# A change to a kernel

A Trainium2 kernel in raw Bass. Each change is traced through the code before it is run; then its result is given, and at the end why.

## The inputs

From the reference program:

~~~python
D_MODEL = 1024
BATCH = 1
SEQ = 1024
DEPTH = 1
D_MIX = D_MODEL
SSM_WIDTH = D_MIX // 2
SSM_GROUP = 16
SSM_GROUPS = SSM_WIDTH // SSM_GROUP
SSM_STATE = 64
MLA_HEADS = 4
QK_NOPE = 128
QK_ROPE = 64
QK_DIM = QK_NOPE + QK_ROPE
V_HEAD = 128
MLA_WIDTH = MLA_HEADS * V_HEAD
Q_LORA = 256
KV_LORA = 128
PLE_DIM = 256
ROPE_THETA = 10000.0
Q_BLOCK = 128
LN_EPS = 1e-5
RMS_EPS = 1e-6
DT_MIN = 1e-3
DT_MAX = 1e-1
MAX_POS_OFFSET = 4096
DEEPNORM_ALPHA = (2 * DEPTH) ** 0.25
DEEPNORM_BETA = (8 * DEPTH) ** -0.25
IN_SPLITS = (SSM_WIDTH, SSM_WIDTH, Q_LORA, KV_LORA, QK_ROPE, MLA_WIDTH)
D_IN = sum(IN_SPLITS)
IN_SPLIT_POINTS = tuple(int(v) for v in np.cumsum(IN_SPLITS)[:-1])
GRID_W = 64
HEAD_DIM = 64
N_HEADS_DIL = 8
N_HEADS_NA = 8
WIDTH_DIL = N_HEADS_DIL * HEAD_DIM
WIDTH_NA = N_HEADS_NA * HEAD_DIM
DIL_PATTERNS = ((128, 1), (512, 4), (2048, 16))
QUERY_BLOCK = 64
NA_ROWS_MAX = 8
NA_COLS = 16
T5_BUCKETS = 32
T5_MAX_DISTANCE = 1024
D_FF = 2816
CONV_WIDTH = 3
def setup_inputs(seed=0):
    out = dict(first_inputs(seed))
    for name, value in second_inputs(seed + 1).items():
        if name != "x":
            out[name + "_2"] = value
    return out
def setup_inputs(seed=0):
    import zlib
    import numpy as np
    out = dict(_drawn_inputs(seed))
    spreads = {}
    factors = {'a_re': 64.0,
     'a_im': 64.0,
     'log_dt': 64.0,
     'b_re': 64.0,
     'b_im': 64.0,
     'c_re': 64.0,
     'c_im': 64.0,
     'b_glu': 8.0,
     'q_norm_g': 8.0,
     'kv_norm_g': 8.0,
     'g_mix_2': 8.0,
     'g_ffn_2': 3.758,
     'conv_b_2': 8.0,
     'g_final_2': 2.704}
    for name, (base, spread) in spreads.items():
        noise = np.random.default_rng([zlib.crc32(name.encode()), seed]).standard_normal(out[name].shape)
        drawn = base * np.exp(spread * noise) if base else spread * noise
        out[name] = __import__('jax').numpy.asarray(drawn.astype(out[name].dtype))
    for name, factor in factors.items():
        out[name] = (out[name] * factor).astype(out[name].dtype)
    return out
~~~

## The kernel

This version passes the check below. Parts that the changes do not touch are left out, as marked.

~~~python
import math
from contextlib import ExitStack
import numpy as np
import concourse.bass as bass
from concourse import mybir
F32 = mybir.dt.float32
I32 = mybir.dt.int32
F32R = mybir.dt.float32r
ALU = mybir.AluOpType
ACT = mybir.ActivationFunctionType
P = 128
SEQ = 1024
D = 1024
FT = D // P
# ... lines 15 to 28 left out
N_UP = 22
# ... lines 30 to 50 left out
def program(nc, t, out):
    with ExitStack() as ctx:
        sems = {}
        def S(name):
            name = ONE_COUNT.get(name, (name, 0))[0]
            if name not in sems:
                sems[name] = ctx.enter_context(nc.semaphore(name))
            return sems[name]
# ... lines 59 to 70 left out
        ps = ctx.enter_context(nc.psum_tensor("ps", [P, 8, BANK], F32))
        def sb(name, cols, dt=F32):
            return ctx.enter_context(nc.sbuf_tensor(f"sb_{name}", [P, cols], dt))
        def page(a, n=1, off=0):
            return cols(a * PAGE + off, (a + n) * PAGE + off)
# ... lines 76 to 81 left out
        ones = sb("ones", P)
        rope_c = sb("rope_c", 2)
        eps = sb("eps", 2)
# ... lines 85 to 133 left out
        X2, X2_SUM = pages(42, FT), page(15)
# ... lines 135 to 165 left out
        HV, HV2, H4 = pages(24, FT), pages(20, FT), pages(16, 4)
# ... lines 167 to 231 left out
        relb, gains, zero = sb("relb", 8), sb("gains", 16), sb("zero", 1)
        na_min, na_sum, na_inv = sb("na_min", 8), sb("na_sum", 8), sb("na_inv", 8)
        values_dram = [nc.dram_tensor(f"values_{i}", (SEQ, 512), F32, kind="Internal").ap() for i in range(2)]
        dist_dram = nc.dram_tensor("bias_by_distance", (HEADS2, 1024), F32, kind="Internal").ap()
        conv = vec[:, VEC["conv_w"][0]:VEC["conv_w"][0] + 8 * N_UP]
        def pg(view, m):
            return view[:, m, :] if isinstance(m, int) else \
                view[:, bass.ds(m, 1), :].rearrange("p k t -> p (k t)")
        def one(view, m):
            return view[:, m:m + 1] if isinstance(m, int) else view[:, bass.ds(m, 1)]
        DVE_STEP = {n: i + 1 for i, n in enumerate((
# ... lines 243 to 249 stand in the diff
        def turned_at(k):
            return slice((k % 2) * BANK + k // 2 * P, (k % 2) * BANK + k // 2 * P + P)
        def odd_copies(items, j):
            return sum(it[2] > P for it in items[:j + 1])
        LAG = 1
        def steps_of(items, per_turn, turns):
            out_, left = [], list(range(len(turns)))
            for i in range(len(items)):
                out_.append(i)
                if left and i == (left[0] + 1) * per_turn + LAG + 2:
# ... lines 260 to 308 left out
        def attention_dve(dve, A, bufs, items, per_turn, turns, scale, before):
            SBUF, PTB = bufs
            n, step, used = len(items), 0, 0
            for what in steps_of(items, per_turn, turns):
# ... lines 313 to 325 left out
                if i < n:
                    bias, w = items[i][1:3]
# ... lines 328 to 331 left out
                    dve.tensor_tensor_reduce(SBUF[i % NSB][:, 0:w], pair[:, 0:w], bias, 1.0,
# ... lines 333 to 354 left out
        def attention_act(act, A, bufs, items, scale):
            SBUF, PTB = bufs
            n = len(items)
            for i in range(n + LAG):
                if i < n:
# ... lines 360 to 363 left out
                    act.activation(SBUF[i % NSB][:, 0:w], SBUF[i % NSB][:, 0:w], ACT.Exp,
                                   bias=stat[:, 4 + i % 4:5 + i % 4], scale=scale,
# ... lines 366 to 521 left out
        def dl_act(act, then):
            for u in range(DL_UNITS + DL_OUT + 1):
# ... lines 524 to 537 left out
                if u < DL_UNITS:
                    for i in range(2):
# ... lines 540 to 542 left out
                        act.activation(x, x, ACT.Exp, bias=na_min[:, k:k + 1], scale=-1.0,
# ... lines 544 to 592 left out
        def na_scores_act(act, u):
            if u < NA_UNITS:
                n = na_unit(u)[3]
                for i in range(2):
# ... lines 597 to 604 left out
                    act.activation(y, x, ACT.Exp, bias=na_min[:, k:k + 1], scale=-1.0,
# ... lines 606 to 712 left out
        NORMS = {"ln_emb": 8, "kv_norm": 1, "q_norm": 2, "ln_1": 8, "rms_mix": 8, "rms_ffn": 8, "final": 8}
        def tiles_to(N, k):
            names = list(NORMS)
            return sum(NORMS[x] for x in names[:names.index(N)]) + k
        def norms_to(N):
            return list(NORMS).index(N) + 1
        def centred_to(N, k):
            return (FT if N == "ln_1" else 0) + k
        def quarters(x):
            return x.rearrange("p (j t) -> p j t", j=4)
        SPREAD = ps[:, 4:8, 0:256]
        def sum_tiles(pe, bank, ones_, x, start, stop):
            for j in range(4):
                mm = pe.matmul(ps[32 * j:32 * j + 32, bank, 0:256], ones_[:, 0:32], x[:, 256 * j:256 * j + 256],
                               start=start, stop=stop)
            return mm
        def spread_tiles(pe, x, bank=4):
            for j in range(4):
                at = slice(32 * j, 32 * j + 32)
                mm = pe.matmul(ps[:, bank + j, 0:256], pick[at, :], x[at, :], start=True, stop=True)
            return mm
        def norm_pe(pe, N, kts, src, ones_, centered, T, ready=None, parts=FT):
            if centered:
                for k in range(parts):
                    ready(k)
                    mm = sum_tiles(pe, 0, ones_, src(k), k == 0, k == parts - 1)
                mm.then_inc(S("norm_mean"), 1)
                pe.wait_ge(S("norm_stat_read"), centred_to(N, FT) // FT)
                spread_tiles(pe, T[2][:, 0:256]).then_inc(S("norm_mean_spread"), 1)
            for k in range(kts):
                pe.wait_ge(S("norm_square"), tiles_to(N, k + 1))
                sum_tiles(pe, 2, ones_, T[k % 2], k == 0, k == kts - 1).then_inc(S("norm_square_used"), 1)
            pe.wait_ge(S("norm_rstd"), norms_to(N))
            spread_tiles(pe, T[2][:, 256:512]).then_inc(S("norm_spread"), 1)
# ... lines 747 to 750 left out
        def summed_to(N, k):
            return tiles_to("rms_ffn", 0) + (FT - ADDED["rms_ffn"]) * SUMMED.index(N) + k - ADDED[N] + 1
        def square_act(act, N, k, src, T):
            if k - 2 >= ADDED[N]:
                act.wait_ge(S("norm_square_used"), summed_to(N, k - 2))
            elif k >= 2:
                act.wait_ge(S("tile_added"), added_to(N, k - 2))
            act.activation(T[k % 2], src(k), ACT.Square).then_inc(S("norm_square"), 1)
        def square_dve(dve, N, k, T):
            if k == 0:
                return
            dve.wait_ge(S("norm_square"), squares_to(N, k + 1))
# ... lines 763 to 765 left out
        def sum_pe(pe, N, T):
            pe.wait_ge(S("tile_added"), added_to(N, ADDED[N] - 1))
            sum_tiles(pe, 0, ones[:], T[2], True, False)
            for k in range(ADDED[N], FT):
                pe.wait_ge(S("norm_square"), squares_to(N, k + 1))
                sum_tiles(pe, 0, ones[:], T[k % 2], False, k == FT - 1).then_inc(S("norm_square_used"), 1)
            pe.wait_ge(S("norm_rstd"), norms_to(N))
            spread_tiles(pe, T[2][:, 256:512]).then_inc(S("norm_spread"), 1)
# ... lines 774 to 782 left out
        def final_summed(i):
            return tiles_to("rms_ffn", 0) + FT - ADDED["rms_ffn"] + 1 + i
        def final_sum_pe(pe, i):
# ... lines 786 to 789 left out
            for q, x in enumerate(terms):
                if q:
                    pe.wait_ge(S("norm_square"), squares_to("final", 0) + 12 + q)
                for j in range(4):
                    mm = pe.matmul(FINAL_SUM[i][32 * j:32 * j + 32, :], ones[:, 0:32],
                                   x[:, P * j:P * j + P], start=q == 0, stop=q == len(terms) - 1)
            mm.then_inc(S("norm_square_used"), 1)
        def final_spread_pe(pe, i):
            pe.wait_ge(S("norm_rstd"), norms_to("final") + i)
# ... lines 799 to 801 left out
            mm.then_inc(S("norm_spread"), 1)
        def final_square_act(act, q):
# ... lines 804 to 807 left out
            act.activation(FINAL_SQUARES[q % 4], half_of(X4[:, k, :], h), ACT.Square).then_inc(S("norm_square"), 1)
        def final_add_dve(dve, q):
            h, first = FINAL_TILES[q][1], q in (1, 5)
            dve.wait_ge(S("norm_square"), squares_to("final", 0) + q + 1)
# ... lines 812 to 816 left out
        def final_root_act(act, i):
            act.wait_ge(S("norm_square_used"), final_summed(i))
            act.activation(FINAL_STD[i], FINAL_SUM[i], ACT.Sqrt, bias=eps[:, 1:2])\
                .then_inc(S("norm_std"), 1)
        def final_rstd_dve(dve, i):
            dve.wait_ge(S("norm_std"), norms_to("final") + i)
            dve.reciprocal(FINAL_STD[i], FINAL_STD[i]).then_inc(S("norm_rstd"), 1)
        def final_scale_dve(dve, i, k):
            dve.wait_ge(S("norm_spread"), norms_to("final") + i)
# ... lines 826 to 828 left out
        def root_act(act, N, T, epscol):
            act.wait_ge(S("norm_square_used"), summed_to(N, FT - 1))
            act.activation(T[2][:, 256:512], ps[:, 0, 0:256], ACT.Sqrt, bias=eps[:, epscol:epscol + 1])\
                .then_inc(S("norm_std"), 1)
        def squares_act(act, N, kts, src, epscol, centered, T):
            for k in range(kts):
                if centered:
                    act.wait_ge(S("norm_centred"), centred_to(N, k + 1))
                if k >= 2:
                    act.wait_ge(S("norm_square_used"), tiles_to(N, k - 1))
                act.activation(T[k % 2], src(k), ACT.Square).then_inc(S("norm_square"), 1)
            act.wait_ge(S("norm_square_used"), tiles_to(N, kts))
            act.activation(T[2][:, 256:512], ps[:, 2, 0:256], ACT.Sqrt, bias=eps[:, epscol:epscol + 1])\
                .then_inc(S("norm_std"), 1)
        def norm_act(act, N, kts, src, dst, gain, bias, epscol, centered, T):
            squares_act(act, N, kts, src, epscol, centered, T)
            for k in range(kts):
                act.wait_ge(S("norm_scaled"), tiles_to(N, k + 1))
                if bias is None:
                    act.activation(dst(k), dst(k), ACT.Copy, scale=gain(k)).then_inc(S("norm_ready"), 1)
                else:
                    act.activation(dst(k), dst(k), ACT.Identity, scale=gain(k), bias=bias(k))\
                        .then_inc(S("norm_ready"), 1)
        def norm_dve(dve, N, kts, src, dst, centered, T):
            rstd_dve(dve, N, kts, src, centered, T)
            for k in range(kts):
                dve.tensor_tensor(quarters(dst(k)), quarters(src(k)), SPREAD, ALU.mult).then_inc(S("norm_scaled"), 1)
        def rstd_dve(dve, N, kts, src, centered, T, between=None):
            if centered:
                dve.wait_ge(S("norm_mean"), centred_to(N, FT) // FT)
                dve.tensor_copy(T[2][:, 0:256], ps[:, 0, 0:256]).then_inc(S("norm_stat_read"), 1)
                dve.wait_ge(S("norm_mean_spread"), centred_to(N, FT) // FT)
                for k in range(kts):
                    dve.tensor_tensor(quarters(src(k)), quarters(src(k)), SPREAD, ALU.subtract)\
                        .then_inc(S("norm_centred"), 1)
            if between:
                between()
            dve.wait_ge(S("norm_std"), norms_to(N))
            dve.reciprocal(T[2][:, 256:512], T[2][:, 256:512]).then_inc(S("norm_rstd"), 1)
            dve.wait_ge(S("norm_spread"), norms_to(N))
        SUM_G2 = small[:, 0:256].rearrange("p (k n) -> p k n", k=FT)
# ... lines 870 to 876 stand in the diff
                   ("h", 3), ("y", 5), ("h", 4), ("y", 6), ("h", 5), ("y", 7), ("h", 6), ("h", 7)]
        def scaled_to(what):
            return tiles_to("ln_1", 0) + [x for x in MIX_DVE if x[0] in "zm" and x[1:] != "ean"].index(what) + 1
        def y_ready(k, what="y"):
            return tiles_to("ln_1", 0) + [x for x in MIX_ACT if x[0] in "yh"].index((what, k)) + 1
        def squares_to(N, k):
            return tiles_to(N, k) - (FT if N in SUMMED else 0)
        LATENT = ps[:, 5:7, :].rearrange("p b (h t) -> p (b h) t", h=2)
        def latent(i):
            return (CKV, "kv_norm", V("kv_norm_g", 0)) if i == 0 else (CQ[:, i - 1, :], "q_norm", V("q_norm_g", i - 1))
        def latent_sums_pe(pe, i):
            pe.wait_ge(S("norm_square"), tiles_to("kv_norm", i + 1))
# ... lines 889 to 892 left out
            mm.then_inc(S("norm_square_used"), 1)
        def latent_spread_pe(pe, N):
            pe.wait_ge(S("norm_rstd"), norms_to(N))
            if N == "q_norm":
                pe.wait_ge(S("norm_scaled"), tiles_to("kv_norm", 1))
# ... lines 898 to 905 left out
            mm.then_inc(S("norm_spread"), 1)
        def latent_square_act(act, i):
            act.activation(TEMPS_2[i], latent(i)[0], ACT.Square).then_inc(S("norm_square"), 1)
        def latent_root_act(act, N, i):
            act.wait_ge(S("norm_square_used"), tiles_to("kv_norm", i + 1))
            at = 256 if N == "q_norm" else 0
            act.activation(LATENT_ROOT[N], ps[:, 7, at:at + 256], ACT.Sqrt, bias=eps[:, 1:2]).then_inc(S("norm_std"), 1)
        def latent_gain_act(act, i):
            x, _, gain = latent(i)
            act.wait_ge(S("norm_scaled"), tiles_to("kv_norm", i + 1))
            act.activation(C_HIGH[i], x, ACT.Copy, scale=gain).then_inc(S("norm_ready"), 1)
        def latent_low_dve(dve, i):
            x, _, gain = latent(i)
            dve.wait_ge(S("norm_ready"), tiles_to("kv_norm", i + 1))
            dve.scalar_tensor_tensor(C_LOW[i], x, gain, C_HIGH[i].bitcast(F32), ALU.mult, ALU.subtract)\
                .then_inc(S("c_low"), 1)
        def latent_rstd_dve(dve, N):
            dve.wait_ge(S("norm_std"), norms_to(N))
            dve.reciprocal(LATENT_ROOT[N], LATENT_ROOT[N]).then_inc(S("norm_rstd"), 1)
        def latent_dve(dve, N, tiles):
            dve.wait_ge(S("norm_spread"), norms_to(N))
            for i in tiles:
                x = quarters(latent(i)[0])
                dve.tensor_tensor(x, x, LATENT, ALU.mult).then_inc(S("norm_scaled"), 1)
# ... lines 930 to 950 left out
        def embed_pe(pe):
            def first_ready(n, s):
# ... lines 953 to 956 left out
                elif s in (0, 2) and n == 1:
                    pe.wait_ge(S("pool_step"), POOL_STEP["w_pp_low0"] + s // 2)
# ... lines 959 to 964 left out
            sum_tiles(pe, 3, ones[:], X_SUM, True, False)
            pe.wait_ge(S("landed3"), 16)
            sum_tiles(pe, 3, ones[:], XN[:, 6, :], False, False)
            sum_tiles(pe, 3, ones[:], XN[:, 7, :], False, True).then_inc(S("norm_mean"), 1)
            pe.wait_ge(S("pp_free"), 4)
            pe.wait_ge(S("norm_stat_read"), 1)
            spread_tiles(pe, TEMPS_1[2][:, 0:256]).then_inc(S("norm_mean_spread"), 1)
            pe.wait_ge(S("act_step"), ACT_STEP["w_pp_high2"])
            pe.wait_ge(S("pool_step"), POOL_STEP["w_pp_low2"])
            pp_products(pe, (8, 9))
            for k in range(FT):
                if k == 3:
                    pp_products(pe, (10,))
                pe.wait_ge(S("norm_square"), k + 1)
                sum_tiles(pe, 3, ones[:], TEMPS_1[k % 2], k == 0, k == FT - 1).then_inc(S("norm_square_used"), 1)
            pe.wait_ge(S("pp_read_dve"), 1)
            pp_products(pe, (11, 12))
            pe.wait_ge(S("norm_rstd"), 1)
            spread_tiles(pe, TEMPS_1[2][:, 256:512]).then_inc(S("norm_spread"), 1)
# ... lines 984 to 1000 left out
        def embed_act(act):
# ... lines 1002 to 1019 left out
            for k in range(FT):
                act.wait_ge(S("norm_centred"), k + 1)
                if k >= 2:
                    act.wait_ge(S("norm_square_used"), k - 1)
                act.activation(TEMPS_1[k % 2], XN[:, k, :], ACT.Square).then_inc(S("norm_square"), 1)
            act.wait_ge(S("norm_square_used"), FT)
            act.activation(TEMPS_1[2][:, 256:512], ps[:, 3, 0:256], ACT.Sqrt, bias=eps[:, 0:1]).then_inc(S("norm_std"), 1)
# ... lines 1027 to 1029 left out
            for k in range(FT):
                act.wait_ge(S("norm_scaled"), k + 1)
                act.activation(XH[k], XN[:, k, :], ACT.Identity, bias=V("ln_emb_b", k)).then_inc(S("norm_ready"), 1)
# ... lines 1033 to 1040 left out
        def embed_dve(dve, link):
            for k in range(1, 6):
                dve.wait_ge(S(f"landed{k // 2}"), 16)
                ins = dve.tensor_tensor(X_SUM, XN[:, 0, :] if k == 1 else X_SUM, XN[:, k, :], ALU.add)
                if k < 5:
                    link(ins)
            ins.then_inc(S("x_added"), 1)
            dve.wait_ge(S("norm_mean"), 1)
            dve.tensor_copy(TEMPS_1[2][:, 0:256], ps[:, 3, 0:256]).then_inc(S("norm_stat_read"), 1)
            dve.wait_ge(S("norm_mean_spread"), 1)
            for k in range(FT):
                dve.tensor_tensor(quarters(XN[:, k, :]), quarters(XN[:, k, :]), SPREAD, ALU.subtract)\
                    .then_inc(S("norm_centred"), 1)
# ... lines 1054 to 1059 left out
            dve.wait_ge(S("norm_std"), 1)
            dve.reciprocal(TEMPS_1[2][:, 256:512], TEMPS_1[2][:, 256:512]).then_inc(S("norm_rstd"), 1)
            dve.wait_ge(S("norm_spread"), 1)
            for k in range(FT):
                dve.wait_ge(S("norm_centred"), k + 1)
                x = quarters(XN[:, k, :])
                dve.scalar_tensor_tensor(x, x, V("ln_emb_g", k), SPREAD, ALU.mult, ALU.mult).then_inc(S("norm_scaled"), 1)
# ... lines 1067 to 1070 left out
        TEMPS_3 = (page(12), page(13), page(14))
# ... lines 1072 to 1233 left out
        def _(sp):
# ... lines 1235 to 1252 left out
            for j in range(4):
                sp.wait_ge(S("norm_scaled"), 2 * j + 2)
# ... lines 1255 to 1456 left out
            for i, h in enumerate(FINAL_HALVES):
                for k in range(FT):
                    sp.wait_ge(S("norm_ready"), tiles_to("final", 8 * i + k + 1))
# ... lines 1460 to 1465 left out
        def _(pool):
# ... lines 1467 to 1482 left out
            for i in range(3):
# ... lines 1484 to 1486 left out
                pool.tensor_tensor(pp_piece(W_PP_LOW, i), pp_piece(W_PP, i), pp_piece(W_PP_HIGH, i).bitcast(F32),
                                   ALU.subtract).then_inc(S("pool_step"), 1)
# ... lines 1489 to 1499 left out
            for i in range(6, N_IN):
# ... lines 1501 to 1503 left out
                if i == 9:
                    pool.wait_ge(S("z_tile"), 8)
                    pool.memset(TM, 0.0).then_inc(S("pool_step"), 1)
# ... lines 1507 to 1525 left out
            def u_low(i):
                raw = (B_UKV, B_UQ, B_UQ + 1)[i] % RING
                pool.wait_ge(S("act_step"), ACT_STEP["ukv_high"] + i)
                pool.tensor_tensor(RING_LOW[raw], ring[:, raw, :], U_HIGH[i].bitcast(F32), ALU.subtract)\
                    .then_inc(S("pool_step"), 1)
# ... lines 1531 to 1533 left out
            pool.memset(CM, 0.0).then_inc(S("pool_step"), 1)
# ... lines 1535 to 1539 left out
            pool.wait_ge(S("pool_step"), POOL_STEP["cm_empty"])
# ... lines 1541 to 1549 left out
            pool.memset(zero[:], 0.0).then_inc(S("pool_step"), 1)
            pool.wait_ge(S("pool_step"), POOL_STEP["zero"])
            pool.wait_ge(S("glu_used"), 4)
            for k in range(4):
                pool.tensor_tensor(MH[k], GS[:, k, :], zero[:, 0:1].to_broadcast((P, PAGE)), ALU.add)\
                    .then_inc(S("pool_step"), 1)
                pool.wait_ge(S("pool_step"), POOL_STEP["zero"] + k + 1)
                pool.tensor_tensor(ML[k], GS[:, k, :], MH[k].bitcast(F32), ALU.subtract).then_inc(S("gs_split"), 1)
            def first_high(j):
                b = B_WOUT + 2 * j
                pool.wait_ge(S(f"w_landed{b % RING}"), 16 * (b // RING + 1))
                pool.tensor_tensor(w_parts_1(b)[0], ring[:, b % RING, :], zero[:, 0:1].to_broadcast((P, PAGE)), ALU.add)\
# ... lines 1562 to 1575 left out
            def split(b, i=0, per=0):
# ... lines 1577 to 1596 left out
                if not (B_WPG + 6 <= b < B_V1 or b == B_UP + 3):
                    pool.tensor_tensor(high, raw, zero[:, 0:1].to_broadcast((P, PAGE)), ALU.add)\
# ... lines 1599 to 1620 left out
            ada_sum(24)
            ada_sum(25)
            for x in PG_ORDER[5:]:
                if x % 2:
                    ada_sum(24 + x // 2)
                else:
                    split(B_WPG + x)
            pool.memset(relb[0:33, :], 1.0).then_inc(S("pool_step"), 1)
            pool.wait_ge(S("pool_step"), POOL_STEP["relb_ones"])
            pool.dma_start(relb[0:32, :], t["rel_bias"]).then_inc(S("relb_landed"), 16)
# ... lines 1631 to 1637 stand in the diff
                m, step = divmod(u - 14, 8)
                b = B_BRANCH + m
                at, n = slice(step % 4 * 256, step % 4 * 256 + 256), nth(b)
                raw, (high, low) = ring[:, b % RING, at], BRANCH_FIRST[2 * m:2 * m + 2]
                if step == 0:
                    pool.wait_ge(S(f"w_landed{b % RING}"), 16 * (b // RING + 1))
                if step < 4:
                    ins = pool.tensor_tensor(high[:, at], raw, zero[:, 0:1].to_broadcast((P, 256)), ALU.add)
                else:
                    pool.wait_ge(S("w_high"), n + 1)
                    ins = pool.tensor_tensor(low[:, at], raw, high[:, at].bitcast(F32), ALU.subtract)
# ... lines 1649 to 1695 left out
        def _(act):
# ... lines 1697 to 1711 left out
            act.activation(stat[:, 0:1], eps[:, 0:1], ACT.Sqrt)
# ... lines 1713 to 1769 left out
            act.wait_ge(S("pool_step"), POOL_STEP["tm_zero"])
# ... lines 1771 to 1834 left out
            for m in range(4):
# ... lines 1836 to 1838 left out
                act.activation(page(20 + m % 2), two(4 + 2 * (m % 2)), ACT.Sigmoid, bias=V("b_glu", m))\
                    .then_inc(S("glu_sig"), 1)
            act.activation(na_sum[:, 0:1], eps[:, 0:1], ACT.Exp)
# ... lines 1842 to 1847 left out
            for k in range(FT):
                act.activation(XN[:, k, :], XN[:, k, :], ACT.Identity, bias=V("ln_emb_b", k)).then_inc(S("x_whole"), 1)
# ... lines 1850 to 1858 left out
                act.activation(w_parts_1(b)[0], ring[:, b % RING, :], ACT.Copy).then_inc(S("w_high"), 1)
            for m in range(8):
                act.wait_ge(*T("pg_tile", m + 1))
                if m < 7:
                    act.activation(X2[:, m, :], two(2 * (m % 2)), ACT.Sigmoid).then_inc(S("pg_free"), 1)
                else:
                    act.activation(X2[:, m, 0:BANK], ps[:, 2, :], ACT.Sigmoid).then_inc(S("pg_free"), 1)
                    act.wait_ge(*T("pg_tile", 9))
                    act.activation(X2[:, m, BANK:], ps[:, 3, :], ACT.Sigmoid).then_inc(S("pg_free"), 1)
                for h in {0: (3,), 1: (4,), 3: (5,), 4: (6,), 5: (7,)}.get(m, ()):
# ... lines 1869 to 1875 stand in the diff
                act.wait_ge(S(ready), count)
                act.activation(HH[k], src[:, k, :], ACT.Copy).then_inc(S("h_high"), 1)
            def biased(k):
                act.wait_ge(S("norm_scaled"), scaled_to(("z", k)))
                act.activation(HV[:, k, :], X2[:, k, :], ACT.Identity, bias=V("ln_b", k)).then_inc(S("norm_ready"), 1)
            def root_mix():
                act.wait_ge(S("mean_square"), 1)
                act.activation(TEMPS_3[2][:, 512:768], TEMPS_3[2][:, 512:768], ACT.Sqrt, bias=eps[:, 1:2])\
                    .then_inc(S("norm_std"), 1)
            def distances():
                act.wait_ge(S("pool_step"), POOL_STEP["dist_masked"])
# ... lines 1887 to 1893 left out
            def mixed_high(k):
                act.wait_ge(S("norm_scaled"), scaled_to(("m", k)))
                act.activation(HH[k], X2[:, k, :], ACT.Identity, scale=gains[:, k:k + 1], bias=ada[:, k:k + 1])\
                    .then_inc(S("norm_ready"), 1)
                if k >= 4:
                    act.wait_ge(S("h_split"), k - 3)
                act.activation(H4[:, k % 4, :], X2[:, k, :], ACT.Identity, scale=gains[:, k:k + 1], bias=ada[:, k:k + 1])\
                    .then_inc(S("h_high"), 1)
            act.wait_ge(S("gains_made"), 1)
            for what in MIX_ACT:
                if what == "root":
                    root_mix()
# ... lines 1906 to 1912 stand in the diff
            act.dma_start(x_spill, HV).then_inc(S("spilled"), 16)
            def values_out(A):
                for j in range(2):
                    act.wait_ge(S(f"{A}_v_tiles"), 2 * j + 2)
                    act.activation(V_ROWS[A][:, 2 * j:2 * j + 2, :], ps[:, 2 * j:2 * j + 2, :], ACT.Copy)\
                        .then_inc(S(f"{A}_v_act"), 1)
                act.wait_ge(S(f"{A}_v_act"), 2)
                act.wait_ge(S(f"{A}_v_dve"), 2)
                act.dma_start(values_dram[A == "na"].rearrange("(s p) d -> p s d", p=P), V_ROWS[A])\
                    .then_inc(S(f"{A}_v_in_dram"), 16)
# ... lines 1923 to 2040 left out
            for k in range(squares, FT):
                act.wait_ge(S("x3_ready"), k + 1)
                if k == FT - 2:
                    act.activation(stat[:, 0:1], eps[:, 0:1], ACT.Sqrt)
# ... lines 2045 to 2047 left out
            for k in range(FT):
                act.wait_ge(S("norm_scaled"), tiles_to("rms_ffn", k + 1))
                act.activation(HH[k], HV2[:, k, :], ACT.Identity, scale=gains[:, 8 + k:9 + k], bias=ada[:, 24 + k:25 + k])\
                    .then_inc(S("h_high"), 1)
            for k in range(FT):
                act.activation(HV2[:, k, :], HV2[:, k, :], ACT.Identity, scale=gains[:, 8 + k:9 + k],
                               bias=ada[:, 24 + k:25 + k]).then_inc(S("norm_ready"), 1)
# ... lines 2055 to 2076 left out
            def centre(n, half, src):
                if n > 0:
                    act.wait_ge(S("ffn_ready"), n)
                act.activation(UPB[:, half, :], src, ACT.Identity, scale=one(conv, n + (2 + half) * N_UP),
                               bias=one(conv, n + (6 + half) * N_UP)).then_inc(S("block_act"), 1)
# ... lines 2082 to 2152 left out
            act.activation(stat[:, 0:1], eps[:, 1:2], ACT.Sqrt)
# ... lines 2154 to 2178 left out
        def _(dve):
            chain = [0]
            def link(ins):
                chain[0] += 1
                ins.then_inc(S("dve_chain"), 1)
                dve.wait_ge(S("dve_chain"), chain[0])
            def tt(o, a, b, op):
                link(dve.tensor_tensor(o, a, b, op))
            def reduce_angle(a, n, between=lambda: None):
                link(dve.tensor_scalar(n, a, 1.0 / _TWO_PI, ROUND, ALU.mult, ALU.add))
                link(dve.tensor_scalar(n, n, ROUND, None, ALU.subtract))
                for part in (TP1, TP2, TP3):
                    if part == TP2:
                        between()
                    link(dve.scalar_tensor_tensor(a, n, -part, a, ALU.mult, ALU.add))
                link(dve.tensor_scalar(a, a, PI_IN, -PI_IN, ALU.min, ALU.max))
# ... lines 2195 to 2201 left out
            def csquare(re, im, t1, t2):
                tt(t1, re, re, ALU.mult)
                tt(t2, im, im, ALU.mult)
                link(dve.scalar_tensor_tensor(im, im, 2.0, re, ALU.mult, ALU.mult))
                tt(re, t1, t2, ALU.subtract)
            link(dve.memset(ones[:], 1.0 / D))
            link(dve.memset(pick[:], 0.0))
            for j in range(4):
                link(dve.memset(pick[32 * j:32 * j + 1, :], 1.0))
            link(dve.memset(ones_q[:], 1.0 / 256))
            link(dve.memset(ones_kv[:], 1.0 / 128))
            dve.memset(eps[:, 0:1], LN_EPS).then_inc(S("eps_set"), 1)
            dve.memset(eps[:, 1:2], RMS_EPS).then_inc(S("eps_set"), 1)
            dve.sem_inc(S("ones_set"), 1)
# ... lines 2216 to 2227 left out
            dve.sem_inc(S("dve_step"), 1)
            embed_dve(dve, link)
# ... lines 2230 to 2232 left out
            link(dve.tensor_scalar(sm(8), sm(9), -2.0, 1.0, ALU.mult, ALU.add))
            PT = ptab[:].rearrange("p (i q j) -> p i q j", i=2, q=PAIRS)
            pre, pim = PT[:, 0], PT[:, 1]
            link(dve.memset(pre[:, :, 0], 1.0))
            link(dve.memset(pim[:, :, 0], 0.0))
# ... lines 2238 to 2242 left out
            link(dve.reciprocal(sm(9), sm(9)))
            link(dve.tensor_scalar(sm(10), pre[:, :, 1], 1.0, None, ALU.subtract))
# ... lines 2245 to 2256 left out
            for k in range(FT):
                dve.wait_ge(S("norm_ready"), tiles_to("ln_emb", k + 1))
# ... lines 2259 to 2291 left out
            dve.sem_inc(S("dve_step"), 1)
# ... lines 2293 to 2303 left out
            link(dve.tensor_scalar(Q1, Q1, -1.0, None, ALU.mult))
            dve.sem_inc(S("dve_step"), 1)
# ... lines 2306 to 2308 left out
            link(dve.memset(EE[:, 0, :, 0], 1.0))
            link(dve.memset(EE[:, 1, :, 0], 0.0))
# ... lines 2311 to 2320 left out
            dve.sem_inc(S("dve_step"), 1)
            def skip():
# ... lines 2323 to 2328 left out
                dve.sem_inc(S("dve_step"), 1)
# ... lines 2330 to 2358 left out
            link(dve.memset(S0[:, :, 0:1], 0.0))
            link(dve.memset(S1[:, :, 0:1], 0.0))
            dve.sem_inc(S("dve_step"), 1)
# ... lines 2362 to 2376 left out
            link(dve.tensor_copy(COS, pos_i))
            dve.wait_ge(S("consts_landed"), 64)
            link(dve.tensor_scalar(COS, COS, rope_c[:, 0:1], None, ALU.mult))
            reduce_angle(COS, SIN, first_keys_low)
            dve.sem_inc(S("dve_step"), 1)
# ... lines 2382 to 2389 left out
            link(dve.tensor_scalar(SIN, SIN, rope_c[:, 1:2], None, ALU.mult))
            tt(COS, page(47), page(47), ALU.mult)
            link(dve.tensor_scalar(COS, COS, -2.0, 1.0, ALU.mult, ALU.add))
            dve.sem_inc(S("dve_step"), 1)
            query_low(2)
            query_low(3)
            def turned_key():
# ... lines 2397 to 2401 left out
                link(dve.tensor_copy(KRH, page(46)))
                tt(KRL, page(46), KRH.bitcast(F32), ALU.subtract)
            for m, own_cos in enumerate((page(35), page(47))):
# ... lines 2405 to 2407 left out
                dve.sem_inc(S("qr_free"), 1)
# ... lines 2409 to 2411 left out
                for i in range(2):
                    own, other = slice(64 * i, 64 * i + 64), slice(64 - 64 * i, 128 - 64 * i)
                    link(dve.tensor_copy(QRS[2 * m + i][own, :], own_cos[own, :]))
                    tt(QRS[2 * m + i][other, :], own_cos[own, :], QRS[2 * m + i][own, :].bitcast(F32), ALU.subtract)
            dve.sem_inc(S("dve_step"), 1)
# ... lines 2417 to 2419 left out
            def gated_state(m):
                link(dve.tensor_tensor(GS[:, m, :].rearrange("p (n s) -> p s n", s=STEP),
                                       GS[:, m, :].rearrange("p (n s) -> p s n", s=STEP),
                                       page(20 + m % 2).rearrange("p (s n) -> p s n", s=STEP), ALU.mult))
                dve.sem_inc(S("glu_used"), 1)
# ... lines 2425 to 2447 left out
            link(dve.scalar_tensor_tensor(small[:, 272:280], VV("ln_g"), 1.0 / D, VV("ln_g"), ALU.mult, ALU.mult))
            link(dve.scalar_tensor_tensor(small[:, 280:288], VV("ln_g"), 1.0 / D, VV("ln_b"), ALU.mult, ALU.mult))
            tt(B_SQUARE, VV("ln_b"), VV("ln_b"), ALU.mult)
            for weights, x in ((SUM_G2, small[:, 272:280]), (SUM_GB, small[:, 280:288])):
                link(dve.tensor_copy(weights, x.unsqueeze(2).to_broadcast((P, FT, 32))))
            dve.wait_ge(S("pp_back"), 16)
            for m in range(FT - 1):
                dve.wait_ge(S("pg_free"), m + 1)
                tt(X2[:, m, :], X2[:, m, :], PP[:, m, :], ALU.mult)
                dve.tensor_tensor(X2[:, m, :], XN[:, m, :], X2[:, m, :], ALU.add).then_inc(S("ple_ready"), 1)
                dve.wait_ge(S("ple_ready"), m + 1)
                if m > 0:
                    if m > 1:
                        dve.wait_ge(S("tile_added"), m - 1)
                    dve.tensor_tensor(X2_SUM, X2_SUM if m > 1 else X2[:, 0, :], X2[:, m, :], ALU.add)\
                        .then_inc(S("tile_added"), 1)
            for h in range(2):
                x, y, z = (half_of(a[:, FT - 1, :], h) for a in (X2, PP, XN))
                dve.wait_ge(S("pg_free"), FT + h)
                tt(x, x, y, ALU.mult)
                dve.tensor_tensor(x, z, x, ALU.add).then_inc(S("ple_ready"), 1)
            dve.wait_ge(S("ple_ready"), FT + 1)
            def modulation_1():
                dve.wait_ge(S("ada_read"), 3)
                tt(ada[:, 0:32], ada_raw[:, 0:32], VV("b_ada")[:, 0:32], ALU.add)
                link(dve.scalar_tensor_tensor(gains[:, 0:8], ada[:, 8:16], 1.0, VV("g_mix"), ALU.add, ALU.mult))
                dve.sem_inc(S("gains_made"), 1)
# ... lines 2475 to 2490 stand in the diff
                tt(square, square, rstd, ALU.mult)
                link(dve.tensor_scalar(square, square, B_MEAN, 0.0, ALU.add, ALU.max))
                dve.sem_inc(S("mean_square"), 1)
            def rstd_mix():
                dve.wait_ge(S("norm_std"), norms_to("rms_mix"))
                dve.reciprocal(square, square).then_inc(S("norm_rstd"), 1)
            def scaled(k):
                if k == 0:
# ... lines 2499 to 2511 stand in the diff
            for what in MIX_DVE:
                if what == "mean":
                    mean_square()
                elif what == "rstd":
                    rstd_mix()
                else:
                    {"z": scaled, "m": mixed_norm, "l": low_mix}[what[0]](what[1])
            def low(base, src, ready=None, tiles=range(FT)):
                for k in tiles:
                    if ready:
# ... lines 2522 to 2543 left out
            def in_sum(n, p, i, t, part, given):
# ... lines 2545 to 2548 left out
                if in_scale(n) == 1.0:
                    ins = dve.tensor_tensor(dst, x, order(part), ALU.add)
                else:
                    ins = dve.scalar_tensor_tensor(dst, x, in_scale(n), part, ALU.mult, ALU.add)
# ... lines 2553 to 2620 left out
            link(dve.scalar_tensor_tensor(gains[:, 8:16], ada[:, 32:40], 1.0, VV("g_ffn"), ALU.add, ALU.mult))
            dve.sem_inc(S("gains_made"), 1)
# ... lines 2623 to 2628 left out
            def out_sum(n, p, what, tile, t):
# ... lines 2630 to 2637 left out
                if what in ("c21", "c12"):
                    dve.wait_ge(S("block_dve"), OUT.dve[what, n])
                    dve.sem_inc(S("x3_ready"), 1)
# ... lines 2641 to 2712 left out
            low(H_FFN, lambda k: HV2[:, k, :], lambda k: dve.wait_ge(S("norm_ready"), tiles_to("rms_ffn", k + 1)))
# ... lines 2714 to 2891 left out
        def _(pe):
# ... lines 2893 to 2908 left out
            def ada_column(a, back):
# ... lines 2910 to 2913 left out
                pe.matmul(ps[:, 4, a - a0:a - a0 + 1], ring[:, ADA_BLOCKS[a] % RING, 0:P], ones[:, 0:1],
                          start=True, stop=True).then_inc(S(back), 1)
            def ada_last(a, back, half_back):
# ... lines 2917 to 2919 left out
                pe.matmul(o[0:64, :], x[:, 0:64], ones[:, 0:1], start=True, stop=True).then_inc(S(half_back), 1)
                pe.matmul(o[64:P, :], x[:, 64:P], ones[:, 0:1], start=True, stop=True).then_inc(S(back), 1)
# ... lines 2922 to 2954 left out
            def in_first():
                for i in range(IN_FIRST):
# ... lines 2957 to 2959 left out
                    elif i == 1:
                        pe.wait_ge(S("norm_scaled"), FT)
# ... lines 2962 to 2965 left out
                    if i == 0:
                        in_products(0, (IN_HIGH[0], IN_LOW[0]), XH, start=True, ready=lambda k:
                                    pe.wait_ge(S("norm_ready"), tiles_to("ln_emb", k + 1))).then_inc(S("win_low_used"), 1)
# ... lines 2969 to 3027 left out
            pe.sem_inc(S("w_used"), B_UKV)
# ... lines 3029 to 3062 left out
            pe.wait_ge(S("pool_step"), POOL_STEP["ukv_low"])
# ... lines 3064 to 3082 left out
            for m in range(4):
                if m == 0:
                    pe.wait_ge(S("norm_scaled"), tiles_to("q_norm", 2))
# ... lines 3086 to 3092 left out
            pe.sem_inc(S("w_used"), 1)
            pe.wait_ge(*T("c_low", 3))
            pe.wait_ge(S("pool_step"), POOL_STEP["uq_low0"])
# ... lines 3096 to 3104 left out
            pe.sem_inc(S("w_used"), 1)
            pe.wait_ge(S("pool_step"), POOL_STEP["uq_low1"])
# ... lines 3107 to 3118 left out
            pe.sem_inc(S("w_used"), 1)
            pe.wait_ge(*T("yg_ready", 4))
            pe.wait_ge(S("qr_free"), 1)
            for m in range(4):
# ... lines 3123 to 3128 left out
                if m % 2:
                    pe.wait_ge(*T("glu_tile", m + 1))
                    pe.sem_inc(S("w_used"), 1)
# ... lines 3132 to 3183 left out
                    if k == FT - 1:
                        mm.then_inc(S("pg_tile"), 1)
                if k == 5:
                    ada_column(24, "raw_used")
            split_with_ada(B_WPG, 24, "pg_tile", "pg_free", "u_ready", UH, UL, 2, None,
                           {2: {4: 25}, 3: {}, 4: {2: 26, 4: 27}, 5: {}, 6: {0: 28, 6: 29}, 7: {6: 30}})
            pe.wait_ge(S("tile_added"), FT - 2)
            sum_tiles(pe, 0, ones[:], X2_SUM, True, False)
            pe.wait_ge(S("ple_ready"), FT + 1)
            sum_tiles(pe, 0, ones[:], X2[:, FT - 1, :], False, True).then_inc(S("norm_mean"), 1)
# ... lines 3194 to 3213 stand in the diff
                      start=True, stop=True).then_inc(S("dist_tile"), 1)
# ... lines 3215 to 3221 stand in the diff
                    for w_, x_ in parts:
                        mm = pe.matmul(ps[:, t, :], x_[2 * b + k][:, t * P:(t + 1) * P],
                                       WR[n % 2 + w_][:, k * BANK:(k + 1) * BANK],
                                       start=b == 0 and k == 0 and w_ == 0 and x_ is HH,
                                       stop=b == 3 and k == 1 and w_ == 2)
                        if (b > 0 or A == "na") and k == 0 and t == 0 and w_ == 0 and x_ is HH:
                            mm.then_inc(S("w_used"), 1)
                    return mm
                for b in range(4):
                    pe.wait_ge(S("w_split"), nth(base + b) + 1)
# ... lines 3232 to 3258 left out
            def block_products(X, inputs, free):
                for s, (n, p) in enumerate(X.order):
# ... lines 3261 to 3286 left out
                    if X is IN and p == 7:
                        for i in late_columns(n):
                            pe.wait_ge(S("late_summed"), i + 1)
                            pe.matmul(ps[:, 3, i:i + 1], late_slot(i)[:, 0:P], ones[:, 0:1], start=True, stop=True)\
# ... lines 3291 to 3323 left out
            pe.sem_inc(S("w_used"), 1)
# ... lines 3325 to 3357 left out
            def up_first():
# ... lines 3359 to 3377 left out
                pe.wait_ge(S("norm_scaled"), tiles_to("rms_ffn", FT))
# ... lines 3379 to 3511 left out
~~~

## The check

Each version is built for the chip and then run in the instruction-level simulator with its race detector on. The run must end, and the outputs must be finite and agree with the reference within bounds. A version can fail by a data race, a semaphore race, a deadlock, NaN or inf, wrong values, a read of memory that it has not written, or a refusal by the build. The simulator fills memory that was never written with NaN and refuses most reads of bytes that still belong to an earlier tile.

## Change 1, to the kernel above

~~~diff
--- before.py
+++ after.py
@@ -243,7 +243,7 @@
             "p_high0", "p_low0", "p_high1", "p_low1", "dt_are", "theta_reduced", "w_table", "cp_table", "tables_built", "g_skip", "states_ready",
             "angle_reduced", "cm_zero", "rotary_ready"))}
         POOL_STEP = {"w_pp_low0": 1, "w_pp_low1": 2, "w_pp_low2": 3, "tm_zero": 4, "ukv_low": 5, "uq_low0": 6, "uq_low1": 7,
-                     "cm_empty": 8, "zero": 9, "relb_ones": 14, "dist_masked": 15}
+                     "cm_empty": 8, "zero": 9, "relb_ones": 14, "dist_masked": 15, "centred": 15}
         ACT_STEP = {"w_pp_high0": 1, "w_pp_high1": 2, "c_ready": 3, "dt_ready": 4, "mag_ready": 5, "sin_ready": 7,
                     "w_pp_high2": 8, "ukv_high": 9, "uq_high0": 10, "uq_high1": 11, "rope_sin": 13}
         block = ctx.enter_context(nc.Block())
@@ -870,7 +870,8 @@
         SUM_GB = ptab[:, 0:256].rearrange("p (k n) -> p k n", k=FT)
         B_SQUARE, B_MEAN = small[:, 256:264], small[:, 264:265]
         RSTD_1, RSTD_MIX = page(15), page(40)
-        MIX_DVE = [("z", 0), "mean", "rstd", ("z", 1), ("z", 2), ("m", 0), ("z", 3), ("m", 1), ("l", 0), ("z", 4), ("m", 2),
+        CENTRED_DVE, MEAN_1 = 6, page(40)
+        MIX_DVE = ["mean", ("z", 0), "rstd", ("z", 1), ("z", 2), ("m", 0), ("z", 3), ("m", 1), ("l", 0), ("z", 4), ("m", 2),
                    ("l", 1), ("z", 5), ("m", 3), ("l", 2), ("z", 6), ("m", 4), ("l", 3), ("z", 7), ("m", 5), ("l", 4),
                    ("m", 6), ("l", 5), ("m", 7), ("l", 6), ("l", 7)]
         MIX_ACT = ["root", ("y", 0), "dist", "copy", ("y", 1), ("h", 0), ("y", 2), ("h", 1), ("y", 3), ("h", 2), ("y", 4),
@@ -1631,7 +1632,9 @@
             pool.wait_ge(*T("pg_tile", 9))
             pool.memset(page(22)[0:HEADS2, :], MASKED).then_inc(S("pool_step"), 1)
             pool.dma_start(page(20, 2)[0:33, :], t["onehot"]).then_inc(S("onehot_landed"), 16)
-            pool.wait_ge(S("ple_ready"), 9)
+            pool.wait_ge(S("norm_stat_read"), 3)
+            for k in range(CENTRED_DVE, FT):
+                pool.tensor_tensor(X2[:, k, :], X2[:, k, :], MEAN_1, ALU.subtract).then_inc(S("pool_step"), 1)
             split_stage(B_V1, 4, 1)
             split_stage(B_V2, 4, 1)
             def branch_first(u):
@@ -1869,7 +1872,18 @@
                     pg_high(h)
             ada_read(24, 8)
             act.activation(stat[:, 0:1], eps[:, 0:1], ACT.Sqrt)
-            squares_act(act, "ln_1", FT, lambda k: X2[:, k, :], 0, True, TEMPS_3)
+            act.wait_ge(S("norm_mean_spread"), 3)
+            act.activation(quarters(MEAN_1), ps[:, 0:4, 0:256], ACT.Copy).then_inc(S("norm_stat_read"), 1)
+            for k in range(FT):
+                if k < CENTRED_DVE:
+                    act.wait_ge(S("norm_centred"), centred_to("ln_1", k + 1))
+                else:
+                    act.wait_ge(S("pool_step"), POOL_STEP["centred"] + k - CENTRED_DVE + 1)
+                if k >= 2:
+                    act.wait_ge(S("norm_square_used"), tiles_to("ln_1", 2 * (k - 2) + 1))
+                act.activation(TEMPS_3[k % 2], X2[:, k, :], ACT.Square).then_inc(S("norm_square"), 1)
+            act.wait_ge(S("norm_square_used"), tiles_to("ln_1", 2 * FT - 1))
+            act.activation(TEMPS_3[2][:, 256:512], ps[:, 2, 0:256], ACT.Sqrt, bias=eps[:, 0:1]).then_inc(S("norm_std"), 1)
             act.wait_ge(S("norm_scaled"), scaled_to(("z", 0)))
             act.activation(quarters(RSTD_1), SPREAD, ACT.Copy).then_inc(S("norm_stat_read"), 1)
             def high(k, ready, count, src):
@@ -1906,7 +1920,7 @@
                 elif what == "dist":
                     distances()
                 elif what == "copy":
-                    act.wait_ge(S("norm_spread"), norms_to("rms_mix"))
+                    act.wait_ge(S("norm_scaled"), scaled_to(("m", 0)))
                     act.activation(quarters(RSTD_MIX), ps[:, 0:4, 0:256], ACT.Copy).then_inc(S("norm_stat_read"), 1)
                 else:
                     (biased if what[0] == "y" else mixed_high)(what[1])
@@ -2475,16 +2489,17 @@
             dve.wait_ge(S("norm_mean"), 2)
             dve.tensor_copy(TEMPS_3[2][:, 0:256], ps[:, 0, 0:256]).then_inc(S("norm_stat_read"), 1)
             dve.wait_ge(S("norm_mean_spread"), 2)
-            for k in range(FT):
+            for k in range(CENTRED_DVE):
                 dve.tensor_tensor(quarters(X2[:, k, :]), quarters(X2[:, k, :]), SPREAD, ALU.subtract)\
                     .then_inc(S("norm_centred"), 1)
             modulation_1()
+            dve.wait_ge(S("norm_square_used"), tiles_to("ln_1", 2 * FT - 1))
+            link(dve.tensor_copy(B_MEAN, ps[:, 0, 256:257]))
             rstd, square = TEMPS_3[2][:, 256:512], TEMPS_3[2][:, 512:768]
             dve.wait_ge(S("norm_std"), norms_to("ln_1"))
             dve.reciprocal(rstd, rstd).then_inc(S("norm_rstd"), 1)
             dve.wait_ge(S("norm_rstd"), norms_to("ln_1"))
             tt(square, ps[:, 3, 0:256], rstd, ALU.mult)
-            link(dve.tensor_copy(B_MEAN, ps[:, 3, 256:257]))
             def mean_square():
                 dve.wait_ge(S("norm_square_used"), tiles_to("rms_mix", FT))
                 link(dve.scalar_tensor_tensor(square, ps[:, 1, 0:256], 2.0, square, ALU.mult, ALU.add))
@@ -2499,13 +2514,18 @@
                     dve.wait_ge(S("norm_spread"), norms_to("ln_1"))
                     x, rstd_1 = quarters(X2[:, k, :]), SPREAD
                 else:
-                    dve.wait_ge(S("norm_stat_read"), 3)
+                    dve.wait_ge(S("norm_stat_read"), 4)
                     x, rstd_1 = X2[:, k, :], RSTD_1
                 dve.scalar_tensor_tensor(x, x, V("ln_g", k), rstd_1, ALU.mult, ALU.mult).then_inc(S("norm_scaled"), 1)
             def mixed_norm(k):
-                dve.wait_ge(S("norm_stat_read"), 4)
                 dve.wait_ge(S("norm_ready"), y_ready(k))
-                dve.tensor_tensor(X2[:, k, :], HV[:, k, :], RSTD_MIX, ALU.mult).then_inc(S("norm_scaled"), 1)
+                if k == 0:
+                    dve.wait_ge(S("norm_spread"), norms_to("rms_mix"))
+                    dve.tensor_tensor(quarters(X2[:, k, :]), quarters(HV[:, k, :]), ps[:, 0:4, 0:256], ALU.mult)\
+                        .then_inc(S("norm_scaled"), 1)
+                else:
+                    dve.wait_ge(S("norm_stat_read"), 5)
+                    dve.tensor_tensor(X2[:, k, :], HV[:, k, :], RSTD_MIX, ALU.mult).then_inc(S("norm_scaled"), 1)
             def low_mix(k):
                 dve.wait_ge(S("h_high"), k + 1)
                 dve.tensor_tensor(HL[k], H4[:, k % 4, :], HH[k].bitcast(F32), ALU.subtract).then_inc(S("h_split"), 1)
@@ -3194,20 +3214,18 @@
             pe.wait_ge(S("norm_stat_read"), 2)
             pe.wait_ge(S("ada_read"), 3)
             spread_tiles(pe, TEMPS_3[2][:, 0:256]).then_inc(S("norm_mean_spread"), 1)
-            for k in range(FT):
-                mm = pe.matmul(ps[:, 3, 256:257], ones[:], B_SQUARE[:, k:k + 1], start=k == 0, stop=k == FT - 1)
+            spread_tiles(pe, TEMPS_3[2][:, 0:256], 0).then_inc(S("norm_mean_spread"), 1)
             for k in range(FT):
                 pe.wait_ge(S("norm_square"), tiles_to("ln_1", k + 1))
+                pe.matmul(ps[:, 0, 256:257], ones[:], B_SQUARE[:, k:k + 1], start=k == 0, stop=k == FT - 1)
                 sum_tiles(pe, 2, ones[:], TEMPS_3[k % 2], k == 0, k == FT - 1)
                 sum_tiles(pe, 3, SUM_G2[:, k, :], TEMPS_3[k % 2], k == 0, k == FT - 1).then_inc(S("norm_square_used"), 1)
-            for k in range(FT):
-                if k == 5:
-                    pe.wait_ge(S("norm_rstd"), norms_to("ln_1"))
-                    spread_tiles(pe, TEMPS_3[2][:, 256:512]).then_inc(S("norm_spread"), 1)
                 sum_tiles(pe, 1, SUM_GB[:, k, :], X2[:, k, :], k == 0, k == FT - 1).then_inc(S("norm_square_used"), 1)
+            pe.wait_ge(S("norm_rstd"), norms_to("ln_1"))
+            spread_tiles(pe, TEMPS_3[2][:, 256:512]).then_inc(S("norm_spread"), 1)
             pe.wait_ge(S("relb_landed"), 16)
             pe.wait_ge(S("onehot_landed"), 16)
-            pe.wait_ge(S("norm_stat_read"), 3)
+            pe.wait_ge(S("norm_stat_read"), 4)
             onehot = page(20, 2)[0:33, :]
             pe.matmul(ps[0:HEADS2, 5, 0:129], relb[0:33, :], onehot[:, 959:1088], start=True, stop=True)
             pe.matmul(ps[0:HEADS2, 7, :], relb[0:33, :], onehot.rearrange("p (x f) -> p f x", f=4)[:, 3, :],
@@ -3215,7 +3233,7 @@
             pe.wait_ge(S("norm_rstd"), norms_to("rms_mix"))
             spread_tiles(pe, TEMPS_3[2][:, 512:768], 0).then_inc(S("norm_spread"), 1)
             pe.wait_ge(S("dist_free"), 3)
-            pe.wait_ge(S("norm_stat_read"), 4)
+            pe.wait_ge(S("norm_stat_read"), 5)
             def values(A, base):
                 def products_of(b, k, t, parts):
                     n = nth(base + b)
~~~

### Trace

1. The diff by hunk.
 - `POOL_STEP` gains `"centred": 15`.
 - `CENTRED_DVE = 6` and `MEAN_1 = page(40)` (also `RSTD_MIX`) appear; `"mean"` moves before `("z", 0)`.
 - Pool: the wait `ple_ready` 9 becomes `norm_stat_read` 3, and Pool subtracts `MEAN_1` from X2 tiles 6 and 7, adding two `pool_step`.
 - ACT: banks 0-3 are copied to `MEAN_1`, and `squares_act` is written out with new counts.
 - ACT `"copy"` now waits for `("m", 0)`.
 - DVE: six subtractions instead of eight; `B_MEAN` is read from bank 0 column 256, and earlier.
 - DVE: `scaled` waits for 4; m0 reads PSUM directly, later m tiles wait for 5.
 - PE: a second spread into banks 0-3, the B_SQUARE group in bank 0 inside the loop, SUM_GB in the same loop, the rstd spread after it; stat waits become 4 and 5.

2. Pool counts. "zero" is 9, four MH additions give 13, `relb_ones` is 14, the MASKED memset is 15. The two subtractions give 16 and 17. ACT waits for 15+6-6+1=16 and 15+7-6+1=17. Sharing 15 with `dist_masked` does no harm, since that names the step already done.

3. `norm_stat_read`. Embedding 1, the DVE mean copy 2, ACT MEAN_1 3, RSTD_1 4, RSTD_MIX 5. Can 3 be reached early? ACT's copy waits `norm_mean_spread` 3; PE gives that only after its own wait for `norm_stat_read` 2. The increments are strictly ordered. The readers follow: Pool 3, z1 onward 4, PE distance matmuls 4, m1 onward 5, PE values 5. `norm_mean_spread` is 1, 2, 3, all from PE in order.

4. Does dropping `ple_ready` 9 on Pool free a page too soon? PE waits `ple_ready` FT+1=9 before `norm_mean`; DVE copies after it, PE spreads after that, ACT increments to 3 after that. The old wait is implied. Pool's read and write of X2[6], X2[7] therefore follow DVE's writes and `tile_added`, and PE's mean reads, since PE completes matmuls in program order. fp32 SBUF operands suit GpSimd.

5. Page 40 at the earlier time. PG operands there would be finished with by PE before `norm_mean`, and PP or XN would have been last read before `ple_ready` 9. The page layout is mostly left out, so no tenant beyond these can be named. The later RSTD_MIX write by ACT follows its waits for `pool_step` 16 and 17, so Pool has finished reading MEAN_1.

6. Second spread into banks 0-3. Earlier readers: ACT sigmoids on banks 0-3 feed `ple_ready`, and the DVE mean copy of bank 0 is covered by `norm_stat_read` 2. DVE meanwhile reads banks 4-7, ACT 0-3; no bank is shared.

7. Can PE overwrite banks 0-3 while ACT still copies MEAN_1? PE's loop has no wait on `norm_stat_read` 3. It waits `norm_square` 12 at k=0, from ACT's Square after the copy. ScalarE's queue is strict FIFO by the Trainium skill's PSUM page, which speaks of the queue; completion order is used by this kernel itself: `mixed_high` writes HH with `norm_ready`, then H4 with `h_high`, and `low_mix` reads HH on `h_high` alone. The same reliance holds here.

8. Accumulation groups. Bank 0 column 256 holds B_SQUARE, bank 2 squares, bank 3 SUM_G2, bank 1 SUM_GB: one group per bank and quadrant. `start` at k=0 clears the bits of bank 0, whose spread values ACT has consumed; k=1..7 accumulate. The PSUM page's rule that a second `first_mm` in a bank and quadrant destroys an open group finds no case.

9. `norm_square_used`. Before ln_1 it is 8+1+2=11. Trip k gives 11+2k+1 after SUM_G2 and 11+2k+2 after SUM_GB. ACT at k=2 waits tiles_to 1 =12, SUM_G2 of tile 0; at k=4, 16, SUM_G2 of tile 2; at k=7, tiles_to 11 =22, SUM_G2 of tile 5. TEMPS_3 slots k%2 are free each time. The root waits 26, tile 7's SUM_G2, and bank 2 is complete. The total is 27 =`tiles_to("rms_mix", FT)`, so later counts hold. The root uses eps column 0, as before.

10. SUM_GB reads X2[k]. `norm_square` for k implies the tile was centred, by DVE for k<6 through `norm_centred` 9..14, by Pool for 6 and 7. Scaling of X2 begins after `norm_spread`, issued after all SUM_GB reads.

11. DVE's `B_MEAN` read: `norm_square_used` 26 follows the last bank 0 matmul on PE, and PE then writes only bank 1. ACT reads bank 2 at that time. DVE's next read is bank 3, finished. B_MEAN is linked before `mean_square` uses it. The rms_mix spread into bank 0 comes after `norm_rstd` from DVE, later than this read.

12. Deadlock around the new order. DVE: mean waits 27 (PE, free), z0 waits the ln_1 spread, which needs only `norm_rstd` already given. ACT copies RSTD_1 after z0, then root waits `mean_square`, already issued. DVE rstd waits root. `scaled_to` skips "mean", so z0,z1,z2,m0 still count 1,2,3,4. No cycle.

13. m0 and "copy". m0 waits `y_ready(0)` and the rms_mix spread; PE reaches that after distance matmuls needing `norm_stat_read` 4, relb and onehot. ACT's y0 comes before "dist" and "copy", so ACT waiting for m0 is safe. m1 waits 5, given by "copy", while y1 needs only z1, which precedes m0. m0's views are both [P,4,256]. ACT reads banks 0-3 only after m0, avoiding a DVE/ACT collision. PE values wait 5, after both readers. What the left-out part of "dist" waits for cannot be checked, but it stood ahead of "copy" already.

14. The rstd spread overwrites banks 4-7. DVE's six subtractions feed ACT's squares and then `norm_std`, so they are done. Distance writes to banks 5 and 7 follow `norm_stat_read` 4, itself after z0's read.

15. Weighing: no count, bank or cycle fails. The riskiest new access is PE's rewriting of banks 0-3 after the MEAN_1 copy, closed by `pe.wait_ge(S("norm_square"), tiles_to("ln_1", k + 1))` on a later ACT instruction. What remains is page 40's unseen tenant. A pass is expected.

Verdict before the run: it passes the check (chance of passing: 84 in 100).

### Result

The version passed the check.

## Why change 1 passed

A near version failed with a data race:

~~~text
PsumBankConflict: PSUM bank conflict (core 0): Activation READ(ps) and the earlier DVE READ(ps) both use PSUM bank 4, partitions 0-31, and nothing orders them: the earlier instruction is DVE instruction #576 and engine Activation is only synchronized with DVE instructions through #570.
Prior Instruction I-7103 : DVE TensorTensor out=[dt.float32@back_set+35840:[[38912, 128], [1, 1024]]] in=[dt.float32@back_set+35840:[[38912, 128], [1, 1024]], dt.float32@ps_set+2048:[[4096, 128], [512, 4], [1, 256]]] op=AluOpType.subtract  update:S[norm_centred]++1
[cut]
~~~

From that version to this one (the hunks that bear on the fault; 2 others are left out):

~~~diff
--- before.py
+++ after.py
@@ -1873,6 +1873,6 @@
             ada_read(24, 8)
             act.activation(stat[:, 0:1], eps[:, 0:1], ACT.Sqrt)
-            act.wait_ge(S("norm_mean_spread"), 2)
-            act.activation(quarters(MEAN_1), SPREAD, ACT.Copy).then_inc(S("norm_stat_read"), 1)
+            act.wait_ge(S("norm_mean_spread"), 3)
+            act.activation(quarters(MEAN_1), ps[:, 0:4, 0:256], ACT.Copy).then_inc(S("norm_stat_read"), 1)
             for k in range(FT):
                 if k < CENTRED_DVE:
@@ -3215,13 +3215,11 @@
             pe.wait_ge(S("ada_read"), 3)
             spread_tiles(pe, TEMPS_3[2][:, 0:256]).then_inc(S("norm_mean_spread"), 1)
-            for k in range(FT):
-                mm = pe.matmul(ps[:, 0, 256:257], ones[:], B_SQUARE[:, k:k + 1], start=k == 0, stop=k == FT - 1)
+            spread_tiles(pe, TEMPS_3[2][:, 0:256], 0).then_inc(S("norm_mean_spread"), 1)
             for k in range(FT):
                 pe.wait_ge(S("norm_square"), tiles_to("ln_1", k + 1))
+                pe.matmul(ps[:, 0, 256:257], ones[:], B_SQUARE[:, k:k + 1], start=k == 0, stop=k == FT - 1)
                 sum_tiles(pe, 2, ones[:], TEMPS_3[k % 2], k == 0, k == FT - 1)
                 sum_tiles(pe, 3, SUM_G2[:, k, :], TEMPS_3[k % 2], k == 0, k == FT - 1).then_inc(S("norm_square_used"), 1)
-                mm = sum_tiles(pe, 1, SUM_GB[:, k, :], X2[:, k, :], k == 0, k == FT - 1)
-            pe.sem_inc(S("norm_square_used"), FT - 1)
-            mm.then_inc(S("norm_square_used"), 1)
+                sum_tiles(pe, 1, SUM_GB[:, k, :], X2[:, k, :], k == 0, k == FT - 1).then_inc(S("norm_square_used"), 1)
             pe.wait_ge(S("norm_rstd"), norms_to("ln_1"))
             spread_tiles(pe, TEMPS_3[2][:, 256:512]).then_inc(S("norm_spread"), 1)
~~~

The easiest break was the `MEAN_1` copy. DVE reads `SPREAD`, `ps[:, 4:8, 0:256]`, for six subtractions while ACT copies the same mean. In the near version ACT also read `SPREAD` after `norm_mean_spread` 2, the count DVE waits for. The message names that pair: DVE `TensorTensor` I-7103, subtract, updating `norm_centred`, against an Activation read of bank 4, with nothing ordering them.

Here PE issues `spread_tiles(pe, TEMPS_3[2][:, 0:256], 0)`, and ACT waits for 3 and reads `ps[:, 0:4, 0:256]`. DVE keeps banks 4-7 and ACT has 0-3, so the unordered reads share no bank.

Banks 0-3 are then rewritten by the sums. `pe.wait_ge(S("norm_square"), tiles_to("ln_1", k + 1))` now stands before the `B_SQUARE` matmul. At k=0 it waits for 12, incremented by an ACT instruction behind the copy. In the near version the `B_SQUARE` loop stood ahead of that wait; kept there with the new copy it would meet ACT in bank 0 (not run).

The deciding rule, that two engines' accesses to one bank and quadrant need an order, reads included, comes from the message and the Trainium skill's PSUM page, which agree.

The trace in hindsight. The forecast was right. Step 6 decided it with "DVE meanwhile reads banks 4-7, ACT 0-3; no bank is shared", and step 7 closed the rewrite of banks 0-3. Recounted: the base is 8+1+2=11; ACT waits for 12, 16 and 22 at k=2, 4 and 7, the root for 26, and the total is 27. `pool_step` reaches 16 and 17, and `norm_centred` runs 9 to 14. Step 5 rested on left-out lines and a guess about page 40's earlier tenant; step 13 left the unseen waits of "dist" open. The pass settles both doubts for the simulator. Step 7's completion order on ScalarE was inferred from a FIFO queue and the kernel's own use; the checker accepted it, which settles nothing about the chip.

To carry over. When a second engine is given a copy of a PSUM value that another engine is reading, check that the two reads are ordered or use different banks, and that the next PSUM writer of the added banks waits on something behind the new read.
